# A change to a kernel

A Trainium2 kernel in Tile. Each change is traced through the code before it is run; then its result is given, and at the end why.

## The inputs

From the reference program:

~~~python
D_MODEL = 1024
BATCH = 1
SEQ = 512
DEPTH = 2
D_PLE = 256
D_LRU = 3 * D_MODEL // 4
D_RET = 3 * D_MODEL // 4
D_SGU = D_MODEL // 2
D_MIX = D_LRU + D_RET + D_SGU
LRU_BLOCKS = 8
LRU_BLOCK_DIM = D_LRU // LRU_BLOCKS
CONV_WIDTH = 4
LRU_C = 8.0
RET_HEADS = 6
RET_HEAD_DIM = D_RET // RET_HEADS
RET_CHUNK = 128
ROPE_BASE = 10000.0
SGU_GROUPS = 4
SGU_GROUP_DIM = D_SGU // SGU_GROUPS
SGU_CHUNK = 128
D_IN = 2 * D_LRU + 4 * D_RET + 3 * D_SGU
EPS = 1e-6
_first_inputs = first_inputs
_narrow_inputs = first_inputs
DEPTH_2 = 1
GRID_W = 64
CTX_LEN = 256
HEAD_DIM = 128
N_Q_HEADS = 4
N_KV_HEADS = 2
Q_PER_KV = N_Q_HEADS // N_KV_HEADS
ATTN_WIDTH = N_Q_HEADS * HEAD_DIM
KV_WIDTH = N_KV_HEADS * HEAD_DIM
AXIS_DIM = HEAD_DIM // 2
ROPE_THETA = 10000.0
Q_BLOCK = 128
CONV_WIDTH_2 = D_MODEL - ATTN_WIDTH
CONV_K = 3
MIX_WIDTH = ATTN_WIDTH + CONV_WIDTH_2
Q_END = ATTN_WIDTH
K_END = Q_END + KV_WIDTH
KV_END = K_END + KV_WIDTH
CB_END = KV_END + CONV_WIDTH_2
N_EXPERTS = 32
def setup_inputs(seed=0):
    out = dict(first_inputs(seed))
    for name, value in second_inputs(seed + 1).items():
        if name != "x":
            out[name + "_2"] = value
    return out
def setup_inputs(seed=0):
    import zlib
    import numpy as np
    out = dict(_drawn_inputs(seed))
    spreads = {}
    factors = {'lru_b_a': 4.919,
     'lru_b_x': 2.79,
     'g_norm2_2': 3.917,
     'g_q_2': 2.812,
     'b_router_2': 4.48,
     'b_gate_up_2': 6.141,
     'b_down_2': 22.208}
    for name, (base, spread) in spreads.items():
        noise = np.random.default_rng([zlib.crc32(name.encode()), seed]).standard_normal(out[name].shape)
        drawn = base * np.exp(spread * noise) if base else spread * noise
        out[name] = __import__('jax').numpy.asarray(drawn.astype(out[name].dtype))
    for name, factor in factors.items():
        out[name] = (out[name] * factor).astype(out[name].dtype)
    return out
~~~

## The kernel

This version passes the check below. Parts that the changes do not touch are left out, as marked.

~~~python
import math
from contextlib import ExitStack, contextmanager
import numpy as np
import concourse.bass as bass
import concourse.tile as tile
from concourse import mybir
from concourse._compat import with_exitstack
F32 = mybir.dt.float32
F32R = mybir.dt.float32r
I32 = mybir.dt.int32
U32 = mybir.dt.uint32
AF = mybir.ActivationFunctionType
OP = mybir.AluOpType
PSUM = bass.MemoryType.PSUM
DRAM = bass.MemoryType.DRAM
EPS = 1e-6
T = 512
D = 1024
# ... lines 19 to 28 stand in the diff
def _reg(name, n):
    global _NCOL
    _COLS[name] = (_NCOL, n)
    _NCOL += n
for _l in range(2):
    for _n, _k in (("mix_norm", 8), ("conv_w", 24), ("conv_b", 6), ("b_a", 6), ("b_x", 6),
                   ("ret_norm", 6), ("ple_norm", 8)):
# ... lines 36 to 47 left out
C_XL, C_GL, C_Q, C_K, C_V, C_G, C_U, C_VS, C_GS = 0, 6, 12, 18, 24, 30, 36, 40, 44
C2_Q, C2_K, C2_V, C2_CB, C2_CC, C2_CX = 0, 4, 6, 8, 12, 16
LRU_TILES = [(0, 0), (0, 1), (1, 0), (1, 1), (1, 2), (2, 1), (2, 2)]
HPERM = np.array([a * 64 + h * 32 + j for h in range(2) for a in range(2) for j in range(32)])
# ... lines 52 to 126 left out
    perm = np.concatenate([128 * h + HPERM for h in range(6)])
# ... lines 128 to 158 left out
    rt = np.zeros((128, 128 + 128 + 32 + 4 + 128 + 32), f)
# ... lines 160 to 164 left out
    tok = j + 128 * np.arange(4)[None, :]
# ... lines 166 to 168 left out
class Kern:
    def __init__(self, tc, ctx, d):
        self.tc, self.nc, self.ctx, self.d = tc, tc.nc, ctx, d
        self.const = ctx.enter_context(tc.tile_pool(name="const", bufs=1))
        self.small = ctx.enter_context(tc.tile_pool(name="small", bufs=2))
# ... lines 174 to 183 left out
    def trp(self, name="trp"):
        return self.ps.tile([128, T], F32, name=name, tag="tr", bufs=2)
    def weight_order(self):
        for l in range(2):
            for g in range(2):
                X, G = ([("w1", l, c0 + 3 * g + c) for c in range(3)] for c0 in (C_XL, C_GL))
# ... lines 190 to 221 left out
            hi = self.wsp.tile([128, 1024], F32R, name="wh", tag="wh")
# ... lines 223 to 226 left out
    def weights(self, key, m=128, held=0):
# ... lines 228 to 238 left out
    def split(self, src, hi, lo):
        ins = self.nc.scalar.activation(hi, src, AF.Copy).ins
        self.nc.vector.tensor_sub(lo, src, hi.bitcast(F32))
        return ins
    def rsqrt(self, src, n, scale=None, x=None):
        nc = self.nc
        y = self.small.tile([128, 8], F32, name="ry", tag="ry")[:, :n]
        t = self.small.tile([128, 8], F32, name="rt", tag="rt")[:, :n]
# ... lines 247 to 250 left out
        for _ in range(3):
# ... lines 252 to 262 left out
    def bcast(self, nat, out, nblk=4, p=None):
# ... lines 264 to 269 left out
        for hf in range(2):
# ... lines 271 to 281 left out
        self.ident = c.tile([128, 128], F32, name="ident")
# ... lines 283 to 288 left out
        self.rt = c.tile([128, 452], F32, name="rt")
        self.vals = c.tile([128, 4, 32, 4], F32R, name="vals")
        self.pos = c.tile([128, 4, 32], F32, name="pos")
        self.cmax = c.tile([128, 1], I32, name="cmax")
        self.cnt = c.tile([128, 32], F32, name="cnt")
        self.mod = c.tile([128, 2, 48], F32, name="mod")
# ... lines 295 to 320 left out
        nc.sync.dma_start(pi_, bass.AP(tensor=d["pos"].tensor, offset=d["pos"].offset, ap=[[0, 128], [1, T]]))
# ... lines 322 to 345 left out
    def norm(self, gain, late=False):
# ... lines 347 to 358 left out
        nat = self.small.tile([128, 4], F32, name="nat", tag="nat")
# ... lines 360 to 367 left out
    def square_sum(self, ss, h, k, scale=1.0, n=T):
# ... lines 369 to 377 left out
        steps = iter(between)
# ... lines 379 to 406 left out
        big = lambda dt=F32: self.tl("l", dt, [128, 3, T])
# ... lines 408 to 535 left out
        rows = self.tl("l", shape=[128, 3, T])
# ... lines 537 to 584 left out
    def out_part(self, tiles, mix, per, scale=None, each=None):
        nk = len(mix)
        for t, key in enumerate(tiles):
# ... lines 588 to 605 left out
        y, nat, rs = self.norm(f"mix_norm{l}")
# ... lines 607 to 631 left out
        sg = self.sgu(l, y, rs, nat, filler)
# ... lines 633 to 712 left out
        nc.scalar.activation(yh, t, AF.Identity, bias=b)
# ... lines 714 to 792 left out
        wk = self.context_kv()
# ... lines 794 to 853 left out
    def scores(self, q, kv, P, early=False):
        nc = self.nc
        X = mybir.AxisListType.X
        scale = 128 ** -0.5
        kt = self.kt[kv]
        for b in range(4):
# ... lines 860 to 869 left out
            st = self.small.tile([128, 8], F32, name="ast", tag="ast")
# ... lines 871 to 898 left out
    def router(self):
        nc, tc, d = self.nc, self.tc, self.d
        X = mybir.AxisListType.X
        a2 = self.modcols("a2", "g_norm2", 0, 32)
        rt = self.rt
# ... lines 904 to 918 left out
        shift, scale = ([self.tl(n) for _ in range(2)] for n in "FE")
# ... lines 920 to 931 left out
        for k in range(8):
            h = self.h[k]
            with tc.high_priority(60):
# ... lines 935 to 937 left out
                yh, yl = (self.tl("mix", F32R) for _ in range(2))
                g = a2[:, k:k + 1]
                nc.scalar.activation(yh, h, AF.Copy, scale=g)
                low = nc.vector.scalar_tensor_tensor(yl, h, g, yh.bitcast(F32), op0=OP.mult, op1=OP.subtract).ins
# ... lines 942 to 944 left out
            if k % 2 == 0:
                raw.append(self.wst.tile([128, 4, 256], F32, name="raw", tag="w") if k < 4 else
                           self.tl("v", shape=[128, 4, 256]))
            p = self.acc("hT")
            for b in range(4):
                nc.tensor.transpose(p[:, b * 128:(b + 1) * 128], h[:, b * 128:(b + 1) * 128], self.ident)
            hr = self.hr[:, :, k * 128:(k + 1) * 128]
            nc.scalar.activation(hr, p.rearrange("p (b f) -> p b f", b=4), AF.Copy)
            nc.gpsimd.tensor_mul(raw[-1][:, :, (k % 2) * 128:(k % 2) * 128 + 128], hr,
# ... lines 954 to 960 stand in the diff
        nc.scalar.activation(ls[:32], pl, AF.Copy)
        pt = self.trp("lt")
        for b in range(4):
            nc.tensor.transpose(pt[:, b * 32:(b + 1) * 32], ls[:32, b * 128:(b + 1) * 128], self.ident[:32, :32])
        lg = lgp[:, :, :32]
        B4 = [128, 4, 32]
        mx = self.small.tile([128, 4, 8], F32, name="mx8")
        nc.vector.tensor_mul(lg, pt[:, :128].rearrange("p (b e) -> p b e", b=4), nat[:, :, None].to_broadcast(B4))
        nc.vector.tensor_add(lg, lg, lb[:, None, :].to_broadcast(B4))
# ... lines 970 to 983 left out
        pos = self.pos
# ... lines 985 to 989 left out
        G = self.tl("E")[:, :128].rearrange("p (b e) -> p b e", b=4)
# ... lines 991 to 1016 left out
    def rows_pools(self):
        self.early.close()
        pool = lambda name, bufs: self.tc.tile_pool(name=name, bufs=bufs, reuse_waits="tile")
        self.xgp = self.moe_pools.enter_context(pool("mxg", 2))
        self.wsts = 3 * [self.moe_pools.enter_context(pool("mwa", 3))]
        self.wsts += [self.moe_pools.enter_context(pool("mw", 1))]
        self.hrow = self.moe_pools.enter_context(ExitStack())
        self.hr = self.hrow.enter_context(pool("mhr", 1)).tile([128, 4, D], F32, name="hr")
    def dense(self):
        nc, tc, d = self.nc, self.tc, self.d
        self.hpool = self.ctx.enter_context(tc.tile_pool(name="hp", bufs=8))
        self.moe_pools = ExitStack()
        with ExitStack() as c:
            right = lambda name, bufs=1: c.enter_context(tc.tile_pool(name=name, bufs=bufs, side="right"))
            self.wst = right("wst", 3)
            late = right("late")
# ... lines 1033 to 1056 left out
    def gu(self, name):
        return self.ps.tile([128, T], F32, name=name, tag="gu", bufs=4)
    def dn(self, name):
        return self.ps.tile([128, T], F32, name=name, tag="dn", bufs=2)
    def slot_columns(self, pool, sl, n, tag="", wide=True):
        nc = self.nc
        t = pool.tile([128, n], F32, name="st", tag="st", bufs=2)
        idx = pool.tile([128, n], I32, name="si", tag=f"si{tag}", bufs=2)
        gate = pool.tile([128, n], F32, name="sg", tag=f"sg2{tag}", bufs=2)
        nc.vector.scalar_tensor_tensor(t, sl[:, :, 1], -65536.0, sl[:, :, 0], op0=OP.mult, op1=OP.add)
        nc.vector.tensor_scalar(idx, t, 65536.0, None, op0=OP.add)
        nc.vector.tensor_add(gate, sl[:, :, 2], sl[:, :, 3])
        if wide:
            return idx, gate
        get = pool.tile([128, 1], I32, name="sn", tag="sn", bufs=2)
        put = pool.tile([128, n], I32, name="sp", tag="sp", bufs=2)
        for h in range(2):
            nc.vector.tensor_scalar(get[64 * h:64 * h + 64], t[64 * h:64 * h + 64, h:h + 1], 65536.0, None, op0=OP.add)
        nc.vector.tensor_scalar(put, t, 2.0, self.odd, op0=OP.mult, op1=OP.add)
        return idx, gate, get, put
    def rows(self, idx):
        return bass.IndirectOffsetOnAxis(ap=idx.bitcast(U32), axis=0)
    def accumulate(self, y, idx, h=1):
        self.nc.gpsimd.indirect_dma_start(out=self.x_d.rearrange("t (h c) -> (t h) c", h=h), out_offset=self.rows(idx),
                                          in_=y, in_offset=None, bounds_check=T * h - 1, oob_is_err=False,
                                          compute_op=OP.add)
    def wload(self, src):
        i = self.nw
        self.nw += 1
        w = self.wsts[i % 8].tile([128, 2048], F32, name="w", tag="w", bufs=1 if i % 8 in (3, 7) else 3)
        self.lastw = self.nc.sync.dma_start(w, src).ins
        return w
    def wsplit(self, src):
        i = self.ns
        self.ns += 1
# ... lines 1092 to 1098 stand in the diff
        for _ in range(n):
            key = next(self.wides, None)
            if key:
                self.ready[key] = self.wsplit(self.tile_of(*key))
    def wide_tiles(self):
        late = []
        for r, narrow in ORDER:
            if narrow:
                yield from late
                late = []
            else:
                yield from (("wgu", r, t) for t in range(4))
                yield from late
                yield from (("wgu", r, t) for t in range(4, 8))
                yield from (("wdn", r, t) for t in range(2))
                late = [("wdn", r, t) for t in range(2, 4)]
    def expert_weights(self, *key):
        return self.ready.pop(key) if key in self.ready else self.wload(self.tile_of(*key))
    @contextmanager
    def in_order(self):
        tc = self.tc
        block = tc.nc.cur_bb.bb
        first = block.instructions[-1]
# ... lines 1122 to 1124 left out
        last = {}
        for i in traced[start:]:
            if i.engine in last:
                tc.add_manual_dep(i, last[i.engine], mybir.DependencyInfo(
# ... lines 1129 to 1138 left out
    def behind(self, first):
        with ExitStack() as c:
            for ins in first:
                c.enter_context(self.tc.issue_after(ins))
            yield
    def residual(self):
        nc, wk = self.nc, self.work
        st = wk.tile([128, D], F32, name="bst", tag="ye", bufs=2)
# ... lines 1147 to 1159 left out
        gt = self.work2.tile([128, T], F32R, name="gT", tag="gT")
        p = self.dn("gT")
        for b in range(4):
            nc.tensor.transpose(p[:96, b * 128:(b + 1) * 128], gn[:, b], self.ident)
        nc.scalar.activation(gt[:96], p[:96], AF.Copy)
        for b in range(4):
            rows = slice(b * 128, (b + 1) * 128)
            for h in range(2):
                p = self.dn("xt")
                nc.tensor.matmul(p, gt[:96, rows], gb[h][:96], start=True, stop=True)
                x = self.hr[:, b, h * 512:h * 512 + 512]
                nc.vector.tensor_add(x, x, p)
            nc.gpsimd.dma_start(self.x_d[rows], self.hr[:, b])
        self.hrow.close()
        self.xp = self.moe_pools.enter_context(self.tc.tile_pool(name="mx", bufs=1, reuse_waits="tile"))
# ... lines 1175 to 1206 stand in the diff
        nc.vector.tensor_scalar(adj, self.rank, NW - 0.5, 64.0, op0=OP.is_gt, op1=OP.mult)
        nc.vector.tensor_add(self.cnt, self.cnt, adj)
        cm = wk.tile([128, 1], F32, name="cm")
        nc.vector.reduce_max(cm, self.cnt, axis=X)
        nc.vector.tensor_copy(self.cmax, cm)
        self.tok = wk.tile([128, 4, 2], F32, name="tok")
        nc.vector.tensor_copy(self.tok[:, :, 0], rt[:, 288:292])
        nc.vector.memset(self.tok[:, :, 1], 1.0)
        self.adj = adj
    def narrow_consts(self):
        nc = self.nc
        v = self.vals.bitcast(F32)
        self.pg = self.xp.tile([128, 3, 4, 32], F32, name="pg")
        nc.vector.tensor_copy(self.pg[:, 0], self.pos)
        for c in range(2):
            nc.vector.tensor_copy(self.pg[:, 1 + c], v[:, :, :, 2 + c])
        nc.vector.tensor_add(self.pos, self.pos, self.adj[:, None, :].to_broadcast([128, 4, 32]))
# ... lines 1224 to 1294 stand in the diff
        xg = self.xg.pop(r)
        xs = [], []
        for hf in range(2):
            with self.tc.high_priority(0 if r else AHEAD):
                p = self.trp("xT")
                for k in range(4):
                    c = (4 * hf + k) * 128
                    nc.tensor.transpose(p[:, k * 128:(k + 1) * 128], xg[:, c:c + 128], self.ident)
                p = p.rearrange("p (k s) -> p k s", k=4)
                if narrow:
                    t = self.xp.tile([128, 4, 128], F32, name="xn", tag="xn", bufs=4)
                    nc.scalar.activation(t, p, AF.Copy)
                    for q in range(2):
                        xs[q].extend(t[:, k, 64 * q:64 * q + 64] for k in range(4))
                else:
                    t = [self.hpool.tile([128, 4, 128], F32R, name="x", tag="h", bufs=8) for _ in range(2)]
                    self.split(p, *t)
                    for i in range(2):
                        xs[i].extend(t[i][:, k] for k in range(4))
            yield
        if narrow:
            self.xs[r], self.xs[r + 1] = xs
        else:
            self.xs[r] = xs
    def gate_up(self, r, hf, fill):
        nc = self.nc
        xh, xl = self.xs[r]
        pg, pl = self.gu("pg"), self.gu("pl")
        for t in range(4):
            wh, wl = (w.rearrange("p (k h c) -> p k h c", k=2, h=2) for w in self.expert_weights("wgu", r, 4 * hf + t))
            for s in range(2):
                k = 2 * t + s
                for x, w in ((xh, wh), (xl, wh), (xh, wl)):
                    first = k == 0 and x is xh and w is wh
# ... lines 1329 to 1340 left out
    def activate(self, r, hf, pg, pl):
        nc = self.nc
        sg = self.early.tile([128, T], F32, name="sg", tag="sg")
# ... lines 1344 to 1350 left out
    def narrow_gate_up(self, r, fill):
# ... lines 1352 to 1354 left out
        pg, pl = self.gu("pg"), self.gu("pl")
        for t in range(4):
# ... lines 1357 to 1364 left out
            if t == 3:
                for h, p in enumerate((pg, pl)):
                    for c in range(2):
                        nc.tensor.matmul(p[64 * c:64 * c + 64], self.rsel[:, h, r:r + 1].bitcast(F32).to_broadcast([128, 64]),
                                         self.bias[:, c * 512:c * 512 + 512].bitcast(F32), start=False, stop=True,
                                         skip_group_check=True)
            fill(t)
        self.activate(r, 0, pg, pl)
    def act_rows(self, r, hf, narrow):
        wk = self.work
        act = self.acts.pop((r, hf))
        p = self.trp("aT")
        for k in range(4):
            self.nc.tensor.transpose(p[:, k * 128:(k + 1) * 128], act[:, k * 128:(k + 1) * 128], self.ident)
        p = p.rearrange("p (k s) -> p k s", k=4)
        if narrow:
            a = wk.tile([128, 4, 128], F32, name="an", tag="ah", bufs=2)
            self.nc.scalar.activation(a, p, AF.Copy)
            self.at[r, hf] = a
            return
# ... lines 1385 to 1391 stand in the diff
        ah, al = self.at.pop((r, hf))
        for t in range(2):
            wh, wl = (w.rearrange("p (k c) -> p k c", k=2) for w in self.expert_weights("wdn", r, 2 * hf + t))
            for s in range(2):
                k = 2 * t + s
                for a, w in ((ah, wh), (ah, wl), (al, wh)):
                    for n in range(2):
                        nc.tensor.matmul(self.pd[n], a[:, k], w[:, s, n * 512:(n + 1) * 512],
# ... lines 1400 to 1405 stand in the diff
        for n in range(2):
            c = slice(n * 512, (n + 1) * 512)
            nc.vector.scalar_tensor_tensor(y[:, c], self.pd[n], self.gate[r], self.g2[:, c], op0=OP.mult, op1=OP.mult)
        self.accumulate(y, self.idx[r])
    def narrow_down(self, r):
        nc, wk = self.nc, self.work
        pd = self.dn("pd")
        a = self.at.pop((r, 0))
        for t in range(4):
            w = self.expert_weights("wdn", r, t).rearrange("p (k c) -> p k c", k=2)
            for s in range(2):
                k = 2 * t + s
                for n in range(2):
                    nc.tensor.matmul(pd[64 * n:64 * n + 64], a[:, k % 4, k // 4 * 64:k // 4 * 64 + 64],
# ... lines 1420 to 1459 stand in the diff
                    if h == 0:
                        nc.gpsimd.tensor_mul(x, x, gf[:, hi])
            with self.tc.high_priority(AHEAD):
                nc.vector.tensor_add(ms[:, 0], ms[:, 0], ms[:, 1])
                r = self.rsqrt(ms[:, 0], 2, 1.0 / D)
            for i in range(2):
                for h in range(2):
                    b = 2 * g + i
                    x, rb = self.xr[h][b], r[:, i:i + 1]
                    if h == 0:
                        nc.scalar.activation(x, x, AF.Copy, scale=rb)
                    else:
                        nc.vector.scalar_tensor_tensor(x, x, rb, gf[:, 512:], op0=OP.mult, op1=OP.mult)
                    nc.sync.dma_start(self.out[b * 128:(b + 1) * 128, halves[h][0]], x)
    def gate_rows(self, g2):
        self.row_bcast(self.mod[:, 0, 40:48], [g2[:, h * 512:(h + 1) * 512] for h in range(2)])
    def expert_consts(self):
        nc = self.nc
        self.sig7 = self.work2.tile([128, 1], F32, name="sig7", bufs=1)
        nc.vector.memset(self.sig7, 7.0)
        nc.scalar.activation(self.sig7, self.sig7, AF.Sigmoid, scale=1.702)
        self.g2 = self.work2.tile([128, D], F32, name="g2")
        self.gate_rows(self.g2)
    def expert_bias(self, pool):
        nc, d = self.nc, self.d
        self.bias = pool.tile([128, 1024], F32R, name="bias")
        self.sel = self.const.tile([128, 2, 32], F32R, name="sel")
        nc.gpsimd.memset(self.sel.bitcast(F32), 0.0)
        st = self.wsts[3].tile([128, 2048], F32, name="bst", tag="w", bufs=1)[:, :1024]
        one = self.one = self.const.tile([128, 1], F32, name="one")
        for h in range(2):
            nc.vector.memset(one[64 * h:64 * h + 64], float(h))
            for r in (64 * h, 64 * h + 32):
# ... lines 1493 to 1501 stand in the diff
            pool = lambda name, bufs=1: c.enter_context(tc.tile_pool(name=name, bufs=bufs, side="right",
                                                                     reuse_waits="tile"))
            late = pool("mlate")
            self.work = late
            self.early = pool("mearly", 2)
            self.work2 = pool("mwork")
            first = pool("mwfirst")
            self.whs = [first, self.early, self.early]
# ... lines 1510 to 1552 stand in the diff
                    self.narrow_gate_up(r, lambda t: fill(t, 0))
                    act = r, 0, 1
                else:
                    self.gate_up(r, 0, lambda t: fill(t, 0))
                if down:
                    down[0](*down[1:])
                if not narrow:
# ... lines 1560 to 1566 stand in the diff
            self.act_rows(*act)
            down[0](*down[1:])
    def overflow(self, out):
        nc, tc, d = self.nc, self.tc, self.d
        pos_d = nc.dram_tensor("pos_rows", [32, 128, 4], F32, kind="Internal").ap()
        val_d = nc.dram_tensor("val_rows", [32, 128, 16], F32, kind="Internal").ap()
        n = nc.values_load(self.cmax[0:1, 0:1], min_val=0, max_val=T)
        with tc.If(n > CAP):
            with ExitStack() as c:
                wk = c.enter_context(tc.tile_pool(name="ow", bufs=1))
# ... lines 1577 to 1579 left out
                nc.vector.tensor_copy(pe, self.pos.rearrange("p b e -> p e b"))
                ve = wk.tile([128, 32, 4, 4], F32, name="ve")
                nc.vector.tensor_copy(ve, self.vals.bitcast(F32).rearrange("p b e c -> p e b c"))
                nc.sync.dma_start(pos_d.rearrange("e p b -> p e b"), pe)
                nc.sync.dma_start(val_d.rearrange("e p c -> p e c"), ve.rearrange("p e b c -> p e (b c)"))
                with tc.For_i(0, 32) as e:
                    one = bass.ds(e, 1)
# ... lines 1587 to 1590 left out
                    def rows(name, src, m):
                        return load(name, [128, m], src[one].to_broadcast([128, m]))
# ... lines 1593 to 1595 left out
                    gu = [load(f"gu{t}", [128, 2048], d["wgu"][one, t].rearrange("e p c -> (e p) c")) for t in range(8)]
                    dn = [load(f"dn{t}", [128, 2048], d["wdn"][one, t].rearrange("e p c -> (e p) c")) for t in range(4)]
                    gu = [w.rearrange("p (k h c) -> p k h c", k=2, h=2) for w in gu]
                    dn = [w.rearrange("p (k c) -> p k c", k=2) for w in dn]
                    for j in range(4):
# ... lines 1601 to 1604 left out
                        for b in range(4):
                            oh = wk.tile([128, 128], F32, name="ooh", tag="ooh")
                            nc.vector.tensor_scalar(oh, self.rt[:, 128:256], pj[:, b:b + 1], None, op0=OP.is_equal)
                            nc.tensor.matmul(ps[:, :4], oh, va[:, 4 * b:4 * b + 4], start=b == 0, stop=b == 3)
                        sl = wk.tile([128, 1, 4], F32, name="osl", tag="osl")
                        nc.vector.tensor_copy(sl[:, 0], ps[:, :4])
                        idx, gate = self.slot_columns(wk, sl, 1)
                        xg = wk.tile([128, D], F32, name="oxg", tag="oxg")
                        nc.gpsimd.memset(xg, 0.0)
                        nc.gpsimd.indirect_dma_start(
                            out=xg, out_offset=None, in_=self.h_d[:, :],
                            in_offset=self.rows(idx),
                            bounds_check=T - 1, oob_is_err=False)
                        xT = wk.tile([128, 8, 128], F32, name="oxT", tag="oxT")
# ... lines 1619 to 1628 left out
                        for hf in range(2):
# ... lines 1630 to 1638 left out
                            sg = wk.tile([128, 512], F32, name="osg", tag="osg")
# ... lines 1640 to 1656 left out
    def final(self, out):
        nc, tc, d = self.nc, self.tc, self.d
        with ExitStack() as c:
            wk = c.enter_context(tc.tile_pool(name="fin", bufs=2))
            gf = wk.tile([128, D], F32, name="gf", bufs=1)
            nc.sync.dma_start(gf, bass.AP(tensor=d["gfin"].tensor, offset=d["gfin"].offset, ap=[[0, 128], [1, D]]))
            for b in range(4):
                x = wk.tile([128, D], F32, name="fx", bufs=4)
# ... lines 1665 to 1674 left out
    k.x_d = tc.nc.dram_tensor("x_rows", [T, D], F32, kind="Internal").ap()
    k.h_d = tc.nc.dram_tensor("h_rows", [T, D], F32, kind="Internal").ap()
# ... lines 1677 to 1698 left out
~~~

## The check

Each version is built for the chip and then run in the instruction-level simulator with its race detector on. The run must end, and the outputs must be finite and agree with the reference within bounds. A version can fail by a data race, a semaphore race, a deadlock, NaN or inf, wrong values, a read of memory that it has not written, or a refusal by the build. The simulator fills memory that was never written with NaN and refuses most reads of bytes that still belong to an earlier tile. Tile gives a tile its slot at its first write; tiles of one tag take their slots in the order in which the code first writes them, while other ready work may be reordered; a deadlock over slots is found when the kernel is built. The race detector takes semaphore waits and drains, with what follows from them, as order. Queue order serves between TensorE's matmuls and transposes, except in the row-tile case below; on another engine it does not order a compute instruction's write after an earlier compute instruction's read, whatever the distance. It also counts as data races, when nothing orders them, two engines on one PSUM bank and 32-partition quadrant, reads included; two matmuls from different row tiles of one tiling mode into one bank and quadrant; and two Pool instructions in which different Q7 cores both read or both write the same 16 partitions, the cores being counted from each operand's start partition. A wait on an engine's compute instruction covers its earlier compute instructions. Most reads of SBUF or PSUM bytes last written under another tensor's name are refused, padding included.

## Change 1, to the kernel above

~~~diff
--- before.py
+++ after.py
@@ -19,10 +19,10 @@
 DC = 8
 CAP = 128
 NW = 16
-ORDER = [(0, 0), (1, 0), (2, 0)]
-for _r in range(3, NW):
-    ORDER += [(_r + NW - 3, 1), (_r, 0)]
-ORDER += [(_r, 1) for _r in range(2 * NW - 3, 32)]
+ORDER = [(0, 0), (1, 0)]
+for _r in range(2, NW):
+    ORDER += [(_r + NW - 2, 1), (_r, 0)]
+ORDER += [(_r, 1) for _r in range(2 * NW - 2, 32)]
 AHEAD = 300
 _COLS = {}
 _NCOL = 0
@@ -954,7 +954,8 @@
                                  scale[k // 4][:, None, (k % 4) * 128:(k % 4) * 128 + 128].to_broadcast([128, 4, 128]))
             if k < 7:
                 yield
-        nat = self.small.tile([128, 4], F32, name="nat2")
+        nat = self.nat = self.small.tile([128, 4], F32, name="nat2", bufs=1)
+        self.a2 = a2
         with tc.issue_after(low):
             nc.vector.tensor_copy(nat, self.rsqrt(self.colsum(ss, sq), 4, 1.0 / D))
         ls = self.tl("C")
@@ -1092,7 +1093,7 @@
         w = self.wload(src)
         hi = self.whs[i % 3].tile([128, 2048], F32R, name="wh", tag="wh", bufs=2 if i % 3 else 1)
         lo = self.wls[i % 3].tile([128, 2048], F32R, name="wl", tag="wl", bufs=2 if i % 3 else 1)
-        with self.behind(self.last if i == 0 else self.urgent if i < 8 else ()):
+        with self.behind((self.hot,) if i == 0 else self.urgent if i < 8 else ()):
             self.split(w, hi, lo)
         return hi, lo
     def split_next(self, n=1):
@@ -1175,32 +1176,32 @@
     def ranks(self):
         nc, rt, wk = self.nc, self.rt, self.work2
         X = mybir.AxisListType.X
-        S = [128, 32, 32]
         iota = rt[:, 256:288]
-        key = wk.tile([128, 32], F32, name="key")
-        nc.vector.tensor_add(key, self.cnt, rt[:, 420:452])
-        big = wk.tile(S, F32, name="big", tag="oh")
-        nc.vector.tensor_tensor(big, key[:, None, :].to_broadcast(S), key[:, :, None].to_broadcast(S), op=OP.is_gt)
-        rank = wk.tile([128, 4, 32], F32, name="rank")
-        nc.vector.reduce_sum(rank[:, 0], big, axis=X)
-        nc.vector.tensor_copy(rank[:, 1:], rank[:, 0:1].to_broadcast([128, 3, 32]))
-        self.rank = rank[:, 0]
-        big = wk.tile(S, F32, name="big", tag="oh")
-        nc.vector.tensor_tensor(big, self.rank[:, None, :].to_broadcast(S), iota[:, :, None].to_broadcast(S),
-                                op=OP.is_equal)
-        nc.vector.tensor_mul(big, big, iota[:, None, :].to_broadcast(S))
-        nc.vector.reduce_sum(key, big, axis=X)
-        self.perm = wk.tile([128, 32], I32, name="perm")
-        nc.vector.tensor_copy(self.perm, key)
-        p = self.trp("rc")
-        nc.tensor.transpose(p[:, :128], rank.rearrange("p a e -> p (a e)"), self.ident)
-        rc = wk.tile([128, 3], F32, name="rc")
-        nc.vector.tensor_copy(rc[:, 0:1], p[:, 0:1])
+        S = [128, 4, 32]
+        buf = wk.tile([128, 256], F32, name="key", tag="slr", bufs=1)
+        key = buf[:, :128].rearrange("p (a e) -> p a e", a=4)
+        nc.vector.tensor_tensor(key, self.cnt[:, None, :].to_broadcast(S), rt[:, None, 420:452].to_broadcast(S), op=OP.add)
+        p = self.trp("kc")
+        nc.tensor.transpose(p[:, :128], key.rearrange("p a e -> p (a e)"), self.ident)
+        rc = wk.tile([128, 4], F32, name="rc")
+        nc.vector.tensor_copy(rc[:, 3:4], p[:, 0:1])
+        more = buf[:, 128:160]
+        nc.vector.tensor_scalar(more, key[:, 0], rc[:, 3:4], None, op0=OP.is_gt)
+        nc.vector.reduce_sum(rc[:, 0:1], more, axis=X)
+        p = self.trp("rk")
+        nc.tensor.transpose(p[:, :128], rc[:, 0:1].to_broadcast([128, 128]), self.ident)
+        self.rank = wk.tile([128, 32], F32, name="rank")
+        nc.vector.tensor_copy(self.rank, p[:, :32])
         nc.vector.tensor_copy(rc[:, 2:3], self.one)
         nc.vector.tensor_scalar(rc[:, 1:2], self.one, -1.0, 1.0, op0=OP.mult, op1=OP.add)
         self.rsel = wk.tile([128, 2, 32], F32R, name="rsel")
         for h in range(2):
             nc.vector.tensor_scalar(self.rsel[:, h], iota, rc[:, 0:1], rc[:, 1 + h:2 + h], op0=OP.is_equal, op1=OP.mult)
+        p = self.trp("perm")
+        nc.tensor.matmul(p[:, :32], rt[:32, 288:289].to_broadcast([32, 128]), self.rsel[:32, 0].bitcast(F32),
+                         start=True, stop=True)
+        self.perm = wk.tile([128, 32], I32, name="perm")
+        nc.vector.tensor_copy(self.perm, p[:, :32])
         self.odd = wk.tile([128, 1], F32, name="odd")
         nc.vector.tensor_scalar(self.odd, self.one, 131072.0, None, op0=OP.add)
         adj = wk.tile([128, 32], F32, name="adj")
@@ -1224,71 +1225,102 @@
         self.g2n = self.xp.tile([128, T], F32, name="g2n")
         for h in range(2):
             nc.vector.tensor_copy(self.g2n[64 * h:64 * h + 64], self.g2[64 * h:64 * h + 64, h * 512:h * 512 + 512])
+    def first_slots(self):
+        self.hots = self.xgp.tile([128, D], F32, name="hots", tag="xg").rearrange("p (q b s) -> p q b s", q=2, b=4)
+        with self.tc.high_priority(AHEAD):
+            for q in range(2):
+                for b in range(4):
+                    hot = self.nc.vector.tensor_scalar(self.hots[:, q, b], self.rt[:, 292:420], self.pos[:, b, q:q + 1],
+                                                       self.nat[:, b:b + 1], op0=OP.is_equal, op1=OP.mult).ins
+                    if q == 0:
+                        self.hot = hot
+    def first_inputs(self, q):
+        nc = self.nc
+        xs = [], []
+        for hf in range(2):
+            with self.tc.high_priority(0 if q else AHEAD):
+                p = self.trp("xT")
+                t = self.early.tile([128, 4, 128], F32, name="x0", tag="sg")
+                for k in range(4):
+                    c = 4 * hf + k
+                    pk = p[:, k * 128:(k + 1) * 128]
+                    for b in range(4):
+                        nc.tensor.matmul(pk, self.hr[:, b, c * 128:(c + 1) * 128], self.hots[:, q, b],
+                                         start=b == 0, stop=b == 3)
+                    g, o = self.a2[:, c:c + 1], self.mod[:, 0, 24 + c:25 + c]
+                    if k % 2:
+                        nc.vector.tensor_scalar(t[:, k], pk, g, o, op0=OP.mult, op1=OP.add)
+                    else:
+                        nc.scalar.activation(t[:, k], pk, AF.Identity, scale=g, bias=o)
+                x = [self.hpool.tile([128, 4, 128], F32R, name="x", tag="h", bufs=8) for _ in range(2)]
+                self.split(t, *x)
+                for i in range(2):
+                    xs[i].extend(x[i][:, k] for k in range(4))
+            yield
+        self.xs[q] = xs
     def slots(self, r, narrow):
-        nc, tc, wk = self.nc, self.tc, self.work2
-        with tc.high_priority(0 if r else AHEAD):
-            if r == 0:
-                pos = self.pos.rearrange("p b e -> p e b")[:, 0:2]
-                vals = self.vals[:, :, 0:2]
+        nc, wk = self.nc, self.work2
+        if r == 0:
+            pos = self.pos.rearrange("p b e -> p e b")[:, 0:2]
+            vals = self.vals[:, :, 0:2]
+        else:
+            S = [128, 2, 12, 32]
+            m = wk.tile([128, 2, 32], F32, name="rm", tag="rm", bufs=1)
+            nc.vector.tensor_tensor(m, self.rank[:, None, :].to_broadcast([128, 2, 32]),
+                                    self.rt[:, 256 + r:258 + r, None].to_broadcast([128, 2, 32]), op=OP.is_equal)
+            t = wk.tile([128, 1024], F32, name="pick", tag="oh")[:, :768].rearrange("p (q j e) -> p q j e", q=2, j=12)
+            nc.vector.tensor_mul(t, self.pg.rearrange("p c b e -> p (c b) e")[:, None].to_broadcast(S),
+                                 m[:, :, None, :].to_broadcast(S))
+            at = wk.tile([128, 2, 12], F32, name="picked", tag="picked", bufs=1)
+            nc.vector.reduce_sum(at, t, axis=mybir.AxisListType.X)
+            vals = wk.tile([128, 4, 2, 4], F32R, name="rvals", tag="rvals", bufs=1)
+            nc.vector.tensor_copy(vals[:, :, :, 0:2], self.tok[:, :, None, :].to_broadcast([128, 4, 2, 2]))
+            for q in range(2):
+                nc.vector.tensor_copy(vals[:, :, q, 2:4], at[:, q, 4:].rearrange("p (c b) -> p b c", c=2))
+            pos = at[:, :, 0:4]
+        oh = wk.tile([128, 2, 4, 128], F32R, name="oh", tag="oh")
+        if narrow:
+            S = [128, 2, 4, 64]
+            for h in range(2):
+                nc.vector.tensor_tensor(oh[:, :, :, 64 * h:64 * h + 64],
+                                        self.rt[:, None, None, 128:192].to_broadcast(S),
+                                        pos[:, :, :, None].to_broadcast(S), op=OP.is_equal)
+        else:
+            S = [128, 2, 4, 128]
+            nc.vector.tensor_tensor(oh, self.rt[:, None, None, 292:420].to_broadcast(S),
+                                    pos[:, :, :, None].to_broadcast(S), op=OP.is_equal)
+        yield
+        yield
+        p = self.trp("slot")
+        for b in range(4):
+            nc.tensor.matmul(p[:8, :256].rearrange("p (q s) -> p q s", q=2),
+                             vals[:, b].rearrange("p e c -> p (e c)"), oh[:, :, b], start=b == 0, stop=b == 3)
+        st = wk.tile([128, 256], F32, name="slr", tag="slr", bufs=1)
+        nc.scalar.activation(st[:8], p[:8, :256], AF.Copy)
+        yield
+        p = self.trp("slotT")
+        for q in range(2):
+            nc.tensor.transpose(p[:, q * 8:q * 8 + 8], st[:8, q * 128:(q + 1) * 128], self.ident[:8, :8])
+        sl = wk.tile([128, 2, 4], F32, name="slc", tag="slc", bufs=2)
+        for q in range(2):
+            nc.vector.tensor_copy(sl[:, q], p[:, 12 * q:12 * q + 4])
+        idx, gate, *more = self.slot_columns(wk, sl, 2, "n" * narrow, not narrow)
+        for q in range(2):
+            self.gate[r + q] = gate[:, q:q + 1]
+            self.idx[r + q] = idx[:, q:q + 1]
+            if narrow:
+                self.put[r + q] = more[1][:, q:q + 1]
+        for q in range(1 if narrow else 2 if r else 0):
+            if narrow:
+                x = self.xp.tile([128, D], F32, name="xgn", tag="xgn", bufs=1)
             else:
-                S = [128, 2, 12, 32]
-                m = wk.tile([128, 2, 32], F32, name="rm", tag="rm", bufs=1)
-                nc.vector.tensor_tensor(m, self.rank[:, None, :].to_broadcast([128, 2, 32]),
-                                        self.rt[:, 256 + r:258 + r, None].to_broadcast([128, 2, 32]), op=OP.is_equal)
-                t = wk.tile([128, 1024], F32, name="pick", tag="oh")[:, :768].rearrange("p (q j e) -> p q j e", q=2, j=12)
-                nc.vector.tensor_mul(t, self.pg.rearrange("p c b e -> p (c b) e")[:, None].to_broadcast(S),
-                                     m[:, :, None, :].to_broadcast(S))
-                at = wk.tile([128, 2, 12], F32, name="picked", tag="picked", bufs=1)
-                nc.vector.reduce_sum(at, t, axis=mybir.AxisListType.X)
-                vals = wk.tile([128, 4, 2, 4], F32R, name="rvals", tag="rvals", bufs=1)
-                nc.vector.tensor_copy(vals[:, :, :, 0:2], self.tok[:, :, None, :].to_broadcast([128, 4, 2, 2]))
-                for q in range(2):
-                    nc.vector.tensor_copy(vals[:, :, q, 2:4], at[:, q, 4:].rearrange("p (c b) -> p b c", c=2))
-                pos = at[:, :, 0:4]
-            oh = wk.tile([128, 2, 4, 128], F32R, name="oh", tag="oh")
-            if narrow:
-                S = [128, 2, 4, 64]
-                for h in range(2):
-                    nc.vector.tensor_tensor(oh[:, :, :, 64 * h:64 * h + 64],
-                                            self.rt[:, None, None, 128:192].to_broadcast(S),
-                                            pos[:, :, :, None].to_broadcast(S), op=OP.is_equal)
-            else:
-                S = [128, 2, 4, 128]
-                hot = nc.vector.tensor_tensor(oh, self.rt[:, None, None, 292:420].to_broadcast(S),
-                                              pos[:, :, :, None].to_broadcast(S), op=OP.is_equal).ins
-                if r == 0:
-                    self.hot = hot
-        yield
-        with tc.high_priority(0 if r else AHEAD):
-            p = self.trp("slot")
-            for b in range(4):
-                nc.tensor.matmul(p[:8, :256].rearrange("p (q s) -> p q s", q=2),
-                                 vals[:, b].rearrange("p e c -> p (e c)"), oh[:, :, b], start=b == 0, stop=b == 3)
-            st = wk.tile([128, 256], F32, name="slr", tag="slr", bufs=1)
-            nc.scalar.activation(st[:8], p[:8, :256], AF.Copy)
-            p = self.trp("slotT")
-            for q in range(2):
-                nc.tensor.transpose(p[:, q * 8:q * 8 + 8], st[:8, q * 128:(q + 1) * 128], self.ident[:8, :8])
-            sl = wk.tile([128, 2, 4], F32, name="slc", tag="slc", bufs=2)
-            for q in range(2):
-                nc.vector.tensor_copy(sl[:, q], p[:, 12 * q:12 * q + 4])
-            idx, gate, *more = self.slot_columns(wk, sl, 2, "n" * narrow, not narrow)
-            for q in range(2):
-                self.gate[r + q] = gate[:, q:q + 1]
-                self.idx[r + q] = idx[:, q:q + 1]
-                if narrow:
-                    self.put[r + q] = more[1][:, q:q + 1]
-            for q in range(1 if narrow else 2):
-                if narrow:
-                    x = self.xp.tile([128, D], F32, name="xgn", tag="xgn", bufs=1)
-                else:
-                    x = self.xgp.tile([128, D], F32, name="xg", tag="xg")
-                if r in (0, NW):
-                    nc.gpsimd.memset(x, 0.0)
-                nc.gpsimd.indirect_dma_start(out=x, out_offset=None, in_=self.h_d[:, :],
-                                             in_offset=self.rows(more[0] if narrow else self.idx[r + q]),
-                                             bounds_check=T - 1, oob_is_err=False)
-                self.xg[r + q] = x
+                x = self.xgp.tile([128, D], F32, name="xg", tag="xg")
+            if r in (2, NW):
+                nc.gpsimd.memset(x, 0.0)
+            nc.gpsimd.indirect_dma_start(out=x, out_offset=None, in_=self.h_d[:, :],
+                                         in_offset=self.rows(more[0] if narrow else self.idx[r + q]),
+                                         bounds_check=T - 1, oob_is_err=False)
+            self.xg[r + q] = x
         yield
     def inputs(self, r, narrow):
         nc = self.nc
@@ -1385,7 +1417,7 @@
         ah, al = (wk.tile([128, 4, 128], F32R, name=f"a{x}", tag=f"a{x}", bufs=2) for x in "hl")
         self.split(p, ah, al)
         self.at[r, hf] = ah, al
-    def down(self, r, hf):
+    def down(self, r, hf, fill=None):
         nc, wk = self.nc, self.work
         if hf == 0:
             self.pd = [self.dn("pd") for _ in range(2)]
@@ -1400,6 +1432,8 @@
                                          start=hf == 0 and k == 0 and a is ah and w is wh,
                                          stop=hf == 1 and k == 3 and a is al)
             self.split_next()
+            if fill:
+                fill(t)
         if hf == 0:
             return
         y = wk.tile([128, D], F32, name="ye", tag="ye", bufs=2)
@@ -1420,40 +1454,56 @@
                                      w[:, s, n * 512:(n + 1) * 512], start=k == 0, stop=k == 7, skip_group_check=True)
         y = wk.tile([128, D], F32, name="ye", tag="ye", bufs=2)[:, :512]
         nc.vector.scalar_tensor_tensor(y, pd, self.gate[r], self.g2n, op0=OP.mult, op1=OP.mult)
+        if (r, 1) in ORDER[-2:]:
+            ys = (self.xp.tile([128, D], F32R, name="ys", tag="xgn", bufs=1) if (r, 1) == ORDER[-2] else
+                  self.whs[0].tile([128, 2048], F32R, name="ys", tag="wh", bufs=1)[:, :D])
+            if (r, 1) == ORDER[-1]:
+                self.finish_first()
+            self.split(y, ys[:, :512], ys[:, 512:])
+            self.ys.append(ys)
         if (r, 1) == ORDER[-1]:
-            self.finish(y)
+            self.finish()
         self.accumulate(y, self.put[r], 2)
     def last_rows(self):
-        nc = self.nc
+        nc, d = self.nc, self.d
+        self.ys, self.fx = [], {}
         self.xr = [[self.hpool.tile([128, T], F32, name="xr", tag="h") for _ in range(4)] for _ in range(2)]
-        tok = self.small.tile([128, 1], F32, name="ltok")
-        nc.vector.tensor_copy(tok, self.idx[ORDER[-1][0]])
-        self.to = self.work2.tile([128, T], F32R, name="to", tag="gT")
+        self.gf = self.xgp.tile([128, D], F32, name="gf", tag="xg")
+        nc.gpsimd.dma_start(self.gf, bass.AP(tensor=d["gfin"].tensor, offset=d["gfin"].offset, ap=[[0, 128], [1, D]]))
+        tok = self.small.tile([128, 2], F32, name="ltok")
+        self.to = self.xgp.tile([128, 2, T], F32R, name="to", tag="xg")
+        for i in range(2):
+            nc.vector.tensor_copy(tok[:, i:i + 1], self.idx[ORDER[i - 2][0]])
+            for b in range(4):
+                nc.vector.tensor_scalar(self.to[:, i, b * 128:(b + 1) * 128], self.rt[:, 128:256], 128.0 * b,
+                                        tok[:, i:i + 1], op0=OP.add, op1=OP.is_equal)
         for b in range(4):
-            nc.vector.tensor_scalar(self.to[:, b * 128:(b + 1) * 128], self.rt[:, 128:256], 128.0 * b, tok,
-                                    op0=OP.add, op1=OP.is_equal)
-    def finish(self, y):
-        nc, d = self.nc, self.d
-        gf = self.wsts[7].tile([128, 2048], F32, name="gf", tag="w", bufs=1)[:, :D]
-        nc.sync.dma_start(gf, bass.AP(tensor=d["gfin"].tensor, offset=d["gfin"].offset, ap=[[0, 128], [1, D]]))
-        ys = self.whs[0].tile([128, 2048], F32R, name="ys", tag="wh", bufs=1)
+            for h in range(2):
+                nc.gpsimd.dma_start(self.xr[h][b], self.x_d[b * 128:(b + 1) * 128, h * 512:h * 512 + 512])
+    def finish_part(self, g, i):
+        for h in range(2):
+            rows = slice(64 * h, 64 * h + 64)
+            for b in (2 * g, 2 * g + 1):
+                if i == 0:
+                    self.fx[h, b] = self.gu("fx") if g == 0 else self.trp("fx") if h == 0 else self.dn("fx")
+                for x in range(2):
+                    self.nc.tensor.matmul(self.fx[h, b], self.to[rows, i, b * 128:(b + 1) * 128],
+                                          self.ys[i][rows, x * 512:x * 512 + 512], start=i + x == 0, stop=i + x == 2)
+    def finish_first(self):
+        self.finish_part(0, 0)
+    def finish(self):
+        nc, d, gf = self.nc, self.d, self.gf
         sq = self.early.tile([128, T], F32, name="fsq", tag="sg")
         halves = [(slice(h * 512, h * 512 + 512), slice(D + h * 512, D + h * 512 + 512)) for h in range(2)]
-        for b in range(4):
-            for h in range(2):
-                with self.tc.issue_after(self.lastw):
-                    nc.sync.dma_start(self.xr[h][b], self.x_d[b * 128:(b + 1) * 128, halves[h][0]])
-        self.split(y, ys[:, :512], ys[:, 512:1024])
+        self.finish_part(0, 1)
+        self.finish_part(1, 0)
+        self.finish_part(1, 1)
         for g in range(2):
             ms = self.small.tile([128, 2, 2], F32, name="fms")
             for h, (hi, lo) in enumerate(halves):
                 for i in range(2):
                     b = 2 * g + i
-                    p = self.gu("fx") if g == 0 else self.trp("fx") if h == 0 else self.dn("fx")
-                    rows = slice(64 * h, 64 * h + 64)
-                    to = self.to[rows, b * 128:(b + 1) * 128]
-                    nc.tensor.matmul(p, to, ys[rows, :512], start=True, stop=False)
-                    nc.tensor.matmul(p, to, ys[rows, 512:1024], start=False, stop=True)
+                    p = self.fx[h, b]
                     x = self.xr[h][b]
                     nc.vector.tensor_add(x, x, p)
                     nc.scalar.activation(sq, x, AF.Square, accum_out=ms[:, h, i:i + 1])
@@ -1493,9 +1543,10 @@
                 nc.sync.dma_start(st[r:r + 32], d["bgu"][:, h * 1024:(h + 1) * 1024])
                 nc.vector.tensor_copy(self.sel[r:r + 32, h], self.ident[r:r + 32, r:r + 32])
         nc.scalar.activation(self.bias, st, AF.Identity, bias=one)
-        for r in (32, 96):
-            nc.vector.scalar_tensor_tensor(self.bias[r:r + 32], st[r:r + 32], one[r:r + 32],
-                                           self.bias[r:r + 32].bitcast(F32), op0=OP.add, op1=OP.subtract)
+        with self.tc.issue_after(self.hot):
+            for r in (32, 96):
+                nc.vector.scalar_tensor_tensor(self.bias[r:r + 32], st[r:r + 32], one[r:r + 32],
+                                               self.bias[r:r + 32].bitcast(F32), op0=OP.add, op1=OP.subtract)
     def moe(self):
         tc = self.tc
         with self.moe_pools as c:
@@ -1510,43 +1561,62 @@
             self.wls = [first, self.work2, self.work2]
             self.wsts += 3 * [pool("mw3", 3)] + [late]
             self.nw, self.ns, self.xp = 0, 0, None
+            self.first_slots()
             self.expert_bias(first)
             self.xs, self.acts, self.idx, self.gate, self.put, self.xg, self.at, self.expert = ({} for _ in range(8))
             self.wides, self.ready = self.wide_tiles(), {}
-            todo = [[] for _ in ORDER]
+            slots, inputs = ([[] for _ in ORDER] for _ in range(2))
             wide = [p for p, x in enumerate(ORDER) if not x[1]]
             before = lambda p: max((q for q in wide if q <= p), default=0)
             for p, (r, narrow) in enumerate(ORDER):
-                if p and (not narrow or (r - NW) % 2 == 0):
-                    todo[before(p - 1)].append((self.inputs, r, narrow))
-            for p, (r, narrow) in enumerate(ORDER):
-                if r and (r - NW * narrow) % 2 == 0:
-                    todo[max(before(p - 3), narrow)].append((self.slots, r, narrow))
-            for _ in self.slots(0, 0):
+                if r > 1 and (not narrow or (r - NW) % 2 == 0):
+                    inputs[before(p - 1)].append((r, narrow))
+                if r > 1 and (r - NW * narrow) % 2 == 0:
+                    slots[max(before(p - 3), 1 - narrow)].append((r, narrow))
+            for _ in self.first_inputs(0):
                 pass
-            for _ in self.inputs(0, 0):
-                pass
-            self.last, self.urgent = self.urgent, (self.hot, self.scaled)
+            self.urgent = self.hot, self.scaled
             act = down = None
             self.split_next(3)
             ordered = c.enter_context(ExitStack())
             for p, (r, narrow) in enumerate(ORDER):
                 if p == 1:
                     ordered.enter_context(self.in_order())
-                steps = (x for f, *a in todo[p] for x in f(*a))
+                def work():
+                    if p == 0:
+                        yield
+                        yield from self.first_inputs(1)
+                        self.ranks()
+                        yield
+                        yield
+                        yield from self.slots(0, 0)
+                    new = [self.slots(*x) for x in slots[p]]
+                    for g in new:
+                        next(g)
+                    if new:
+                        yield
+                    late = [x for x in inputs[p] if any(y[0] <= x[0] < y[0] + 2 for y in slots[p])]
+                    for x in inputs[p]:
+                        if x not in late:
+                            yield from self.inputs(*x)
+                    for g in new:
+                        yield from g
+                    for x in late:
+                        for _ in range(2):
+                            yield
+                        yield from self.inputs(*x)
+                steps = work() if not narrow else iter(())
                 def fill(t, hf):
-                    if t == (-1 if narrow and not ORDER[p - 1][1] else 1) and act:
+                    if t == (-1 if narrow and not ORDER[p - 1][1] else 1) and hf < 2 and act:
                         self.act_rows(*act)
-                    if t > 0 and p + hf or t == 3:
-                        next(steps, None)
-                    if p == 0 and (t, hf) == (0, 1):
+                    if t == 0 and hf == 0 and p == 0:
+                        with self.behind(self.urgent):
+                            self.expert_consts()
+                    if t == 0 and hf == 1 and p == 0:
                         with self.behind(self.urgent):
                             self.residual()
                             self.narrow_consts()
-                    if t == 0 and p + hf == 0:
-                        with self.behind(self.urgent):
-                            self.expert_consts()
-                            self.ranks()
+                    next(steps, None)
                 if p == 31:
                     self.last_rows()
                 if narrow:
@@ -1560,7 +1630,7 @@
                     act = r, 0, 0
                     self.gate_up(r, 1, lambda t: fill(t, 1))
                     act = r, 1, 0
-                    self.down(r, 0)
+                    self.down(r, 0, lambda t: fill(t, 2))
                 for _ in steps:
                     pass
                 down = (self.narrow_down, r) if narrow else (self.down, r, 1)
~~~

### Trace

1. The hunks in order.
 - `ORDER`: two wide experts first. It becomes p0 (0,0), p1 (1,0), p2 (16,1), p3 (2,0), p4 (17,1), p5 (3,0), p6 (18,1), p7 (4,0), ... p29 (15,0), p30 (30,1), p31 (31,1).
 - Router: `self.nat` (bufs=1) and `self.a2` are kept.
 - `wsplit`: the first split is queued behind `self.hot`.
 - `ranks`: a PE transpose replaces the 32x32 compare. Scratch is tag "slr"; PSUM tag "tr" is used three times.
 - `first_slots`/`first_inputs`: `hots` in tag "xg", matmuls into "tr", `x0` in tag "sg", x in tag "h".
 - `slots`: two more yields, no gather for r=0, memset at r=2 and r=16.
 - `down`: a fill callback.
 - `narrow_down`, `last_rows`, `finish_part`, `finish`: experts 30 and 31 bypass the DRAM rows. Tags "xgn", "wh", "xg", "h" and PSUM gu/tr/dn are used.
 - `expert_bias`: an issue-after edge.
 - `moe`: lists `slots` and `inputs`, and a generator `work()` that starts several `slots` before finishing any.

2. `ranks` values. `key` is repeated four times and transposed, so `p[:, 0:1]` holds key[e] on partition 32a+e. `more` counts larger keys, giving rank[e] there. Transposing `rc[:, 0:1].to_broadcast([128, 128])` puts rank[e] at column e on every partition. `perm`: `rt[:32, 288:289]` is the token column, j on partition j, and `rsel[:32, 0]` is one where iota equals the rank (`one` is 0 on partitions 0..63). The sum over e of e times that is perm[r]. Both operands are F32. This closes on `tok = j + 128 * ...`.

3. `first_inputs`. `hots` is 2*4*128 = 1024 columns, exactly D. Each pk is a four-matmul group, finished before the next group starts in that bank. By the Trainium skill's PSUM page, a first matmul clears bits and not data, so earlier columns survive. DVE and ACT alternate on the bank, but within one tile such accesses are serialised. Does `hr` still hold the router's rows? `residual` adds into it at fill (0,1); `first_inputs(1)` is traced at fills t=1 and t=2 of hf 0. It does. The pool of `a2` is in left-out lines.

4. p=0 timing. Next 1 yields, 2 and 3 give the two input halves, 4 runs `ranks`. Fill (0,1) runs `narrow_consts` (with `adj` set), then next 5. Nexts 6 to 9 run `slots(0,0)`; next 10 starts `slots(16,1)`. `self.pg`, `self.rank` and `self.tok` exist by then. `slots(0,0)` now reads `pos` after `adj` was added, which is harmless if experts 0 and 1 rank first; the tie column `rt[420:452]` is left out.

5. Tag "h" has 8 slots: 4 for x0, 4 for x1. `inputs(2)` is traced at p=1, after `gate_up(0)`, so it takes x0's slots. `xr` at p=31 needs all 8, and the last wide x is read at p=29. Closed.

6. The tail. ys[0] is on tag "xgn", whose last gather is read by `inputs(30)` at p=29. `to` and `gf` take the two "xg" slots after xg[14] and xg[15] are read. `fx` fills 4 gu, 2 tr and 2 dn banks; the start flag is i+x==0 only and the stop flag i+x==2 only. Row halves h go to different banks. `xr` is loaded before the accumulates of 30 and 31 are traced. Closed.

7. The `slots` list. A narrow entry goes to `before(p - 3)`, a wide one to max(that, 1).
 - (16,1) at p=2: `slots[0]`.
 - (2,0) at p=3: `slots[1]`.
 - (18,1) at p=6: before(3)=3.
 - (4,0) at p=7: before(4)=3.
 So `slots[3]` holds two generators, and so do 7, 11, 15, 19 and 23.

8. The question at p=3: `for g in new: next(g)` runs the first section of both before either continues. Do their single-buffered tiles allow that? First `slots(18,1)` writes "rm", "pick" (tag "oh"), "picked", `rvals` (`tag="rvals", bufs=1`) and then `oh` (tag "oh", no bufs given). `self.work2 = pool("mwork")` with `bufs=1` as default, so "oh" has one slot. It then stops at its first yield. The only reader of `oh` and `vals` is the matmul after the second yield:
 `vals[:, b].rearrange("p e c -> p (e c)"), oh[:, :, b]`.
 Next, `slots(4,0)` runs `t = wk.tile([128, 1024], F32, name="pick", tag="oh")` and `nc.vector.tensor_mul(t, ...)`. That first write needs the slot of 18's `oh`, so it waits for 18's matmul, traced later. Its `rvals` write would wait for the same matmul.

9. Can that matmul run before the DVE multiply? From p==1 `in_order` is entered, and its printed lines tie each traced instruction to `last[i.engine]`, so each engine keeps code order. Trace of p=3:
 - hf 0, t=0: both first sections, yield.
 - t=1: `act_rows` of 16 takes a "tr" bank, released by ACT; `inputs(3,0)` (in `inputs[3]`, not late, since 3 is in neither pair) takes a "tr" bank for hf 0.
 - t=2: the second half takes another "tr" bank.
 - t=3: `slots(18)` reaches its second yield.
 - hf 1, t=0: `p = self.trp("slot")` and the matmul.
 Tag "tr" has 2 banks, so "slot" needs the first xT bank released. That release needs `self.split(p, *t)`, whose `self.nc.vector.tensor_sub(lo, src, ...)` sits on DVE after the multiply of `slots(4)`.

10. The cycle: the multiply of 4 waits for the release of 18's `oh`; that waits for 18's matmul; that waits for the xT bank; that waits for the DVE subtract; that is ordered behind the multiply. Earlier the generators ran one after another (`for f, *a in todo[p] for x in f(*a)`), so 18's matmul was traced before the next "oh" tile. Could another slot open? "oh" and "rvals" are both one deep on printed lines. Could DVE slip past? The visible `in_order` lines chain it; the left-out lines there are the only unseen part.

11. Ranking. The values, the PSUM use and the tail close as traced. The slot cycle at p=3 depends on no timing and is met when the build schedules the slots. The forecast is a deadlock over the single "oh"/"rvals" slot of `work2`, caused by starting `slots(18,1)` and `slots(4,0)` together.

Verdict before the run: it deadlocks (chance of passing: 7 in 100).

### Result

The version deadlocked.

~~~text
DeadlockException: Deadlock detected!
Tile pick_11950 (needed by I-11951, InstTensorTensor from kernel.py::1272) is waiting for a slot of tag 'oh' of pool 'mwork' (bufs=1); all of that tag's slots are held by oh_11945.
Tile w_12116 (needed by I-12117, InstDMACopy from kernel.py::1088) is waiting for a slot of tag 'w' (without tag= or offset=, a tile's tag is its name) of pool 'mw3' (bufs=3); all of that tag's slots are held by w_11972, w_12006, w_12041.
If the tiles on a line above must be live at the same time, raise bufs= for their tag or give some of them another tag.
  line 1765, in kernel: with tile.TileContext(nc) as tc:
~~~

## Trying a fix

Steps 8 to 10 found it: pick_11950 is the tile of slots(4,0), oh_11945 that of slots(18,1), in mwork's single oh slot. The w_12116 wait on mw3 is likely a consequence. Starting only the first generator early cures oh and rvals, without more SBUF.

~~~diff
--- before.py
+++ after.py
@@ -1592,5 +1592,5 @@
                         yield from self.slots(0, 0)
                     new = [self.slots(*x) for x in slots[p]]
-                    for g in new:
+                    for g in new[:1]:
                         next(g)
                     if new:
~~~

The second generator now starts after the first has traced its matmul and gather, at p=3 and every later pair, so pick and rvals find their slots releasable. It costs one more step: the second gather falls on the tenth fill, or in the drain, still before inputs(4,0) at p=5. No space is added. The remaining risk is a fault hidden so far, in the PSUM groups, the tail through xgn and xg, or values and races. Chance of passing: 68 in 100.

The patched version passed the check.

The pass confirms the slot cycle, and that no fault it hid fails the check; the patched version was not run on a chip. The patch cures the fault: the second generator starts after the first has traced its matmul. It gives up only that generator's early first section. The tenth fill in the forecast rests on left-out lines of `gate_up`. Two slots each for "oh" and "rvals" would be another place to mend, untested for space.

## Why change 1 failed

A tile of a one-slot tag can be written only after the last use of the tile before it; where `in_order` keeps each engine's instructions as traced, that use has to be reachable without passing the waiting write. The first half comes from the code and the message, the second from the printed lines of `in_order`. Before change 1, `for f, *a in todo[p] for x in f(*a)` finished one generator before the next began.

On a chip. The build stops while the instructions are being ordered, so no program exists and nothing reaches a chip.

The trace in hindsight. Steps 7 and 8 decided it: two generators in one list, one "oh" slot.

Step 1 is false in "experts 30 and 31 bypass the DRAM rows": `self.accumulate(y, self.put[r], 2)` still runs for both; only the final sum takes them from `ys`.

Step 9's loop through the xT bank follows the printed lines, but the message names no "tr" tile. Its second line shows `w` tiles, so weight splits are likely stuck behind the multiply too; whether they close a loop of their own is not printed. Step 10 admits left-out `in_order` lines; the result fits the chain that the printed ones show. Steps 3 and 4 left `a2`'s pool and the tie column open. The patched version keeps those parts, and its pass answers them for the simulator only.

To carry over. When a change starts several generators before finishing any, list the tags each holds across its yields with their slot counts, and check whether the next one's first section needs a slot that only a later traced instruction frees, above all while engine order is pinned to trace order.
